# Stage order of the second-norm step in the mixer schedule, and the TensorE handoff from the gate transposes to the gate products

A Trainium2 kernel in raw Bass, reviewed for correctness before it was run.

## The reference

~~~python
import jax, jax.numpy as jnp
from jax import lax
import numpy as np
D_MODEL = 1024
BATCH = 1
SEQ = 512
DEPTH = 1
HEAD_DIM = 64
ATT_Q_HEADS = 8
ATT_KV_HEADS = 2
ATT_GROUP = ATT_Q_HEADS // ATT_KV_HEADS
WINDOW = 128
ROPE_THETA = 10000.0
SGU_HEADS = 8
SGU_CHUNK = 128
ATT_WIDTH = ATT_Q_HEADS * HEAD_DIM
KV_WIDTH = ATT_KV_HEADS * HEAD_DIM
SGU_WIDTH = SGU_HEADS * HEAD_DIM
MIX_WIDTH = ATT_WIDTH + SGU_WIDTH
IN_COLS = ATT_WIDTH + 2 * KV_WIDTH + 2 * SGU_WIDTH
SPLITS = (ATT_WIDTH, ATT_WIDTH + KV_WIDTH, ATT_WIDTH + 2 * KV_WIDTH,
          ATT_WIDTH + 2 * KV_WIDTH + SGU_WIDTH)
PEER_HEADS = 8
PEER_N_KEYS = 128
PEER_N_EXPERTS = PEER_N_KEYS * PEER_N_KEYS
PEER_TOPK = 16
PEER_QDIM = 256
PEER_TOKEN_BLOCK = 128
EPS = 1e-6
kernel_name = "hybrid_sgu_swa_sink_peer_block"
def rms_norm(x, g):
    xf = x.astype(jnp.float32)
    y = xf * lax.rsqrt(jnp.mean(xf * xf, axis=-1, keepdims=True) + EPS)
    return (y * g.astype(jnp.float32)).astype(x.dtype)
def layer_norm(x, g, b):
    xf = x.astype(jnp.float32)
    mu = jnp.mean(xf, axis=-1, keepdims=True)
    var = jnp.mean(jnp.square(xf - mu), axis=-1, keepdims=True)
    y = (xf - mu) * lax.rsqrt(var + EPS) * g.astype(jnp.float32) + b.astype(jnp.float32)
    return y.astype(x.dtype)
def rope(x, pos):
    half = HEAD_DIM // 2
    inv = ROPE_THETA ** (-jnp.arange(half, dtype=jnp.float32) / half)
    ang = pos.astype(jnp.float32)[:, None] * inv[None, :]
    cos = jnp.cos(ang)[None, :, None, :]
    sin = jnp.sin(ang)[None, :, None, :]
    xf = x.astype(jnp.float32)
    x1, x2 = xf[..., :half], xf[..., half:]
    out = jnp.concatenate([x1 * cos - x2 * sin, x2 * cos + x1 * sin], axis=-1)
    return out.astype(x.dtype)
def sliding_window_attention(q, k, v, sinks):
    B, S = q.shape[0], q.shape[1]
    nb = S // WINDOW
    qb = q.reshape(B, nb, WINDOW, ATT_KV_HEADS, ATT_GROUP, HEAD_DIM)
    kb = k.reshape(B, nb, WINDOW, ATT_KV_HEADS, HEAD_DIM)
    vb = v.reshape(B, nb, WINDOW, ATT_KV_HEADS, HEAD_DIM)
    pad = ((0, 0), (1, 0), (0, 0), (0, 0), (0, 0))
    kcat = jnp.concatenate([jnp.pad(kb[:, :-1], pad), kb], axis=2)
    vcat = jnp.concatenate([jnp.pad(vb[:, :-1], pad), vb], axis=2)
    s = jnp.einsum('bnqhgd,bnkhd->bnhgqk', qb, kcat,
                   preferred_element_type=jnp.float32) * (HEAD_DIM ** -0.5)
    blk = jnp.arange(nb)[:, None, None] * WINDOW
    qpos = blk + jnp.arange(WINDOW)[None, :, None]
    kpos = blk - WINDOW + jnp.arange(2 * WINDOW)[None, None, :]
    diff = qpos - kpos
    valid = (diff >= 0) & (diff < WINDOW) & (kpos >= 0)
    s = jnp.where(valid[None, :, None, None, :, :], s, -jnp.inf)
    sink = sinks.astype(jnp.float32).reshape(ATT_KV_HEADS, ATT_GROUP)[None, None, :, :, None, None]
    m = jnp.maximum(jnp.max(s, axis=-1, keepdims=True), sink)
    p = jnp.exp(s - m)
    p = p / (jnp.sum(p, axis=-1, keepdims=True) + jnp.exp(sink - m))
    o = jnp.einsum('bnhgqk,bnkhd->bnqhgd', p.astype(v.dtype), vcat)
    return o.reshape(B, S, ATT_WIDTH).astype(q.dtype)
def chunked_spatial_gating(u, v, w_s, b_s, ln_g, ln_b):
    B, S = u.shape[0], u.shape[1]
    nc = S // SGU_CHUNK
    vn = layer_norm(v, ln_g, ln_b)
    vc = vn.reshape(B, nc, SGU_CHUNK, SGU_HEADS, HEAD_DIM)
    causal = jnp.tril(jnp.ones((SGU_CHUNK, SGU_CHUNK), dtype=bool))
    w = jnp.where(causal[None], w_s, 0).astype(v.dtype)
    mixed = jnp.einsum('hts,bcshd->bcthd', w, vc) + b_s.T.astype(v.dtype)[None, None, :, :, None]
    return (u * mixed.reshape(u.shape)).reshape(B, S, SGU_WIDTH)
def hybrid_mixer(h, w_in, w_s, b_s, sgu_ln_g, sgu_ln_b, sinks, g_att_out, g_sgu_out, w_out):
    B, S, _ = h.shape
    proj = h @ w_in
    q, k, v, u_s, v_s = jnp.split(proj, SPLITS, axis=-1)
    pos = jnp.arange(S)
    q = rope(q.reshape(B, S, ATT_Q_HEADS, HEAD_DIM), pos)
    k = rope(k.reshape(B, S, ATT_KV_HEADS, HEAD_DIM), pos)
    v = v.reshape(B, S, ATT_KV_HEADS, HEAD_DIM)
    att = sliding_window_attention(q, k, v, sinks)
    u_s = jax.nn.gelu(u_s, approximate=False).reshape(B, S, SGU_HEADS, HEAD_DIM)
    v_s = jax.nn.gelu(v_s, approximate=False).reshape(B, S, SGU_HEADS, HEAD_DIM)
    sgu = chunked_spatial_gating(u_s, v_s, w_s, b_s, sgu_ln_g, sgu_ln_b)
    y = jnp.concatenate([rms_norm(att, g_att_out), rms_norm(sgu, g_sgu_out)], axis=-1)
    return y @ w_out
def peer_ffn(h, w_query, sub_keys, expert_down, expert_up):
    B, S, D = h.shape
    T = B * S
    ht = h.reshape(T, D)
    q = (ht @ w_query).reshape(T, PEER_HEADS, 2, PEER_QDIM // 2)
    sc = jnp.einsum('thpd,hpnd->thpn', q, sub_keys, preferred_element_type=jnp.float32)
    sub_s, sub_i = lax.top_k(sc, PEER_TOPK)
    cand_s = sub_s[:, :, 0, :, None] + sub_s[:, :, 1, None, :]
    cand_i = sub_i[:, :, 0, :, None] * PEER_N_KEYS + sub_i[:, :, 1, None, :]
    top_s, top_j = lax.top_k(cand_s.reshape(T, PEER_HEADS, PEER_TOPK * PEER_TOPK), PEER_TOPK)
    experts = jnp.take_along_axis(cand_i.reshape(T, PEER_HEADS, PEER_TOPK * PEER_TOPK), top_j, axis=-1)
    gates = jax.nn.softmax(top_s, axis=-1)
    nblk = T // PEER_TOKEN_BLOCK
    HK = PEER_HEADS * PEER_TOPK
    def block(args):
        xb, eb, gb = args
        u = jnp.take(expert_down, eb, axis=0)
        a = jax.nn.gelu(jnp.einsum('tkd,td->tk', u, xb), approximate=False)
        w = jnp.take(expert_up, eb, axis=0)
        return jnp.einsum('tk,tkd->td', gb * a, w)
    out = lax.map(block, (ht.reshape(nblk, PEER_TOKEN_BLOCK, D),
                          experts.reshape(nblk, PEER_TOKEN_BLOCK, HK),
                          gates.reshape(nblk, PEER_TOKEN_BLOCK, HK).astype(h.dtype)))
    return out.reshape(B, S, D)
def setup_inputs(seed: int = 0) -> dict:
    key = jax.random.key(seed)
    ks = jax.random.split(key, 24)
    f32 = jnp.float32
    L, D = DEPTH, D_MODEL
    nrm = lambda k, shape, s: jax.random.normal(k, shape, f32) * s
    gain = lambda k, shape: 1.0 + 0.05 * jax.random.normal(k, shape, f32)
    return {
        "x": jax.random.normal(ks[0], (BATCH, SEQ, D), f32),
        "c": jax.random.normal(ks[1], (BATCH, D), f32),
        "w_ada": nrm(ks[2], (L, D, 6 * D), 0.5 * D ** -0.5),
        "b_ada": nrm(ks[3], (L, 6 * D), 0.02),
        "g_pre_mix": gain(ks[4], (L, D)),
        "g_post_mix": gain(ks[5], (L, D)),
        "g_pre_ffn": gain(ks[6], (L, D)),
        "g_post_ffn": gain(ks[7], (L, D)),
        "w_in": nrm(ks[8], (L, D, IN_COLS), D ** -0.5),
        "w_s": nrm(ks[9], (L, SGU_HEADS, SGU_CHUNK, SGU_CHUNK), SGU_CHUNK ** -0.5),
        "b_s": 1.0 + nrm(ks[10], (L, SGU_HEADS, SGU_CHUNK), 0.02),
        "sgu_ln_g": gain(ks[11], (L, SGU_HEADS, HEAD_DIM)),
        "sgu_ln_b": nrm(ks[12], (L, SGU_HEADS, HEAD_DIM), 0.02),
        "sinks": nrm(ks[13], (L, ATT_Q_HEADS), 0.5),
        "g_att_out": gain(ks[14], (L, ATT_WIDTH)),
        "g_sgu_out": gain(ks[15], (L, SGU_WIDTH)),
        "w_out": nrm(ks[16], (L, MIX_WIDTH, D), MIX_WIDTH ** -0.5),
        "w_query": nrm(ks[17], (L, D, PEER_HEADS * PEER_QDIM), D ** -0.5),
        "sub_keys": nrm(ks[18], (L, PEER_HEADS, 2, PEER_N_KEYS, PEER_QDIM // 2), (PEER_QDIM // 2) ** -0.5),
        "expert_down": nrm(ks[19], (L, PEER_N_EXPERTS, D), D ** -0.5),
        "expert_up": nrm(ks[20], (L, PEER_N_EXPERTS, D), PEER_HEADS ** -0.5),
    }
def reference(x, c, w_ada, b_ada, g_pre_mix, g_post_mix, g_pre_ffn, g_post_ffn,
              w_in, w_s, b_s, sgu_ln_g, sgu_ln_b, sinks, g_att_out, g_sgu_out, w_out,
              w_query, sub_keys, expert_down, expert_up):
    c_act = jax.nn.silu(c)
    for l in range(DEPTH):
        mod = c_act @ w_ada[l] + b_ada[l]
        sh1, sc1, gt1, sh2, sc2, gt2 = [m[:, None, :] for m in jnp.split(mod, 6, axis=-1)]
        h = rms_norm(x, g_pre_mix[l]) * (1.0 + sc1) + sh1
        y = hybrid_mixer(h, w_in[l], w_s[l], b_s[l], sgu_ln_g[l], sgu_ln_b[l], sinks[l],
                         g_att_out[l], g_sgu_out[l], w_out[l])
        x = x + gt1 * rms_norm(y, g_post_mix[l])
        h = rms_norm(x, g_pre_ffn[l]) * (1.0 + sc2) + sh2
        y = peer_ffn(h, w_query[l], sub_keys[l], expert_down[l], expert_up[l])
        x = x + gt2 * rms_norm(y, g_post_ffn[l])
    return x
_drawn_inputs = setup_inputs
def setup_inputs(seed=0):
    import zlib
    import numpy as np
    out = dict(_drawn_inputs(seed))
    spreads = {}
    factors = {'g_post_ffn': 4.131, 'b_s': 3.058, 'sgu_ln_b': 3.895, 'sinks': 7.413}
    for name, (base, spread) in spreads.items():
        noise = np.random.default_rng([zlib.crc32(name.encode()), seed]).standard_normal(out[name].shape)
        drawn = base * np.exp(spread * noise) if base else spread * noise
        out[name] = __import__('jax').numpy.asarray(drawn.astype(out[name].dtype))
    for name, factor in factors.items():
        out[name] = (out[name] * factor).astype(out[name].dtype)
    return out
~~~

## The kernel before

This version passed the check below.

Parts that the change does not touch are left out, as marked.

~~~python
from contextlib import ExitStack
import numpy as np
import concourse.bass as bass
from concourse import mybir
from concourse.alu_op_type import AluOpType as ALU
F32 = mybir.dt.float32
BF16 = mybir.dt.bfloat16
U32 = mybir.dt.uint32
ACT = mybir.ActivationFunctionType
AX_X = mybir.AxisListType.X
P = 128
D, SEQ = 1024, 512
NB = SEQ // P
KD = D // P
HD = 64
QH, KVH = 8, 2
GROUP = QH // KVH
SGU_H = 8
ATT_W, KV_W, SGU_W = QH * HD, KVH * HD, SGU_H * HD
IN_COLS = ATT_W + 2 * KV_W + 2 * SGU_W
TK_IN_W = {NB - 2: (0, 1), NB - 1: (4, 5)}
PROJ = [(0, ATT_W), (ATT_W, 2 * KV_W), (ATT_W + 2 * KV_W, SGU_W), (ATT_W + 2 * KV_W + SGU_W, SGU_W)]
PH, TOPK, NKEY = 8, 16, 128
HP = PH * 2
DENSE_B = 2
DT = DENSE_B * P
GATHER_B = NB - DENSE_B
UNITS = GATHER_B * PH
TILES = NKEY
TILES_UNIT = TILES // UNITS
QUARTERS = 4
QUNITS = UNITS // QUARTERS
GT2_PIECES = 4
QT = TILES // QUARTERS
BATCH = 8
SHARE = 4
BATCHES = DT // BATCH
assert BATCHES == QUNITS * TILES_UNIT
TRING = 4
EPS = 1e-6
MASKED = -1e30
REMOVED = -3e38
RING = 4
PARTS = TOPK // RING
WRING = 6
ADA_CHUNKS = 6 * KD
SH1, SC1, GT1, SH2, SC2, GT2 = range(6)
COL_C, COL_BADA, COL_G1, COL_G2, COL_GOUT, N_COLS = 0, 8, 56, 64, 72, 80
def steps():
    out = [("N", 0), ("ADA_COL", SH1), ("ADA_COL", SC1)]
    for s in range(NB):
        out.append(("T", s))
        if s >= 1:
            out.append(("S1", s - 1))
        if s >= 3:
            out.append(("F2", s - 3))
        if s + 1 < NB:
            out.append(("N", s + 1))
        if s >= 1:
            out.append(("LN", s - 1))
        out.append(("P", s))
        if s == 0:
            out.append(("ADA_ROW", GT1))
        if s == 1:
            out += [("ADA_COL", SH2), ("ADA_COL", SC2)]
        if s >= 1:
            out += [("S2", s - 1), ("G", s - 1)]
        if s >= 2:
            out.append(("W", s - 2))
        if s >= 1:
            out.append(("O", s - 1))
        if s >= 2:
            out += [("W2", s - 2), ("F1", s - 2)]
    a, z = NB - 2, NB - 1
    out += [("S1", z), ("F2", a - 1), ("Q", 0), ("LN", z), ("S2", z), ("G", z), ("W", a), ("O", z), ("W2", a), ("F1", a),
            ("TK", 2), ("Q", 1), ("TK", 3), ("F2", a), ("W", z), ("W2", z), ("F1", z), ("Q", 2), ("TK", 6), ("F2", z),
            ("Q", 3)] + [("TK", n) for n in range(7, DENSE_B * PH)]
    out += [("Q", 4 + g) for g in range(4)] + [("TURN", 0), ("ADA_ROW", GT2)]
    return out
def bank_turns(names):
    return {name: (n % 2, n // 2) for n, name in enumerate(names)}
def matmul_uses():
    out = []
    for stage, b in steps():
        if stage in ("ADA_COL", "ADA_ROW"):
            out += [("ada", b, half) for half in range(2)]
        elif stage == "P":
            out += [("proj", b, c) for c in range(len(PROJ))]
        elif stage == "W":
            out += [("y", b, half) for half in range(2)]
        elif stage == "Q":
            out += [("query", 4 * b + j) for j in range(4)] + [("score", b, tb) for tb in range(2)]
    return bank_turns(out)
def chunk_signals(mm_uses):
    out, counted = [], 0
    for stage, b in steps():
        if stage in ("ADA_COL", "ADA_ROW"):
            for half in range(2):
                for m in range(4):
                    if m < 3:
                        counted += 1
                        out.append((None, counted))
                    else:
                        out.append(mm_uses["ada", b, half])
        elif stage == "Q":
            out += [mm_uses["query", 4 * b + j] for j in range(4)]
    return out
def transpose_uses():
    out = []
    for stage, b in steps():
        if stage == "T":
            out += [("x", b, half) for half in range(2)]
        elif stage == "S1":
            out += [("q", b), ("k", b)]
        elif stage == "O":
            out += [("prob", b, g, j) for g in range(KVH) for j in range(2)]
        elif stage == "W":
            out += [("mix", b, half) for half in range(2)]
        elif stage == "F2":
            out += [("ffn", b, half) for half in range(2)]
    out += [("h2", b, half) for b in range(DENSE_B, NB) for half in range(2)]
    out += [("onehot", 0), ("onehot", 1)]
    return bank_turns(out)
def hybrid_block(nc, x, cols, rows, w_ada, w_in, w_s, b_s, sinks, w_out, w_query, keys, down, up,
                 down_tiles, cos_tab, sin_tab, masks, ident_in, iota_in, out):
    MM, TR = matmul_uses(), transpose_uses()
    x1_dram = nc.dram_tensor("x1_kept", (NB, P, D), F32, kind="Internal").ap()
    with ExitStack() as ctx:
        def sb(name, shape, dt=F32):
            return ctx.enter_context(nc.sbuf_tensor(name, shape, dt))
        def psum(name, shape):
            return ctx.enter_context(nc.psum_tensor(name, shape, F32))
        def sem(name):
            return ctx.enter_context(nc.semaphore(name))
        W = sb("W", [P, KD * IN_COLS + KD * D])
        win_sb = W[:, 0:KD * IN_COLS].rearrange("p (k n) -> p k n", k=KD)
        wout_sb = W[:, KD * IN_COLS:KD * (IN_COLS + D)].rearrange("p (k n) -> p k n", k=KD)
        w_at = [0]
        def from_w(n):
            w_at[0] += n
            return W[:, w_at[0] - n:w_at[0]]
        cand = from_w(TOPK * TOPK)
        best_d = from_w(DT).rearrange("p (u k) -> p u k", k=TOPK)
        key_s2 = from_w(2 * P).rearrange("p (a n) -> p a n", a=2)
        key_s = from_w(2 * P).rearrange("p (a n) -> p a n", a=2)
        onehot = from_w(2 * TOPK * TOPK).rearrange("p (a j) -> p a j", j=TOPK)
        chosen = from_w(2 * DT)
        gates_d = from_w(DT)
        index = from_w(UNITS * TOPK).bitcast(U32)
        gates = from_w(UNITS * TOPK)
# ... lines 151 to 180 left out
        WORK = 15488
# ... lines 182 to 263 left out
        tr_full = [sem(f"tr_full{i}") for i in range(2)]
        tr_free = [sem(f"tr_free{i}") for i in range(2)]
        c_rows_ready = sem("c_rows_ready")
        c_ready = sem("c_ready")
# ... lines 268 to 364 left out
        N_CONSTS = 13
        block = ctx.enter_context(nc.Block())
        @block.sync
        def _(sp):
            USED = chunk_signals(MM)
# ... lines 370 to 442 left out
        def _(pool):
# ... lines 444 to 449 left out
            for stage, b in steps():
                if stage == "N":
                    rsqrt(x_ms, x_rs, b + 1, st[:, 0:1])
                elif stage == "LN":
                    rsqrt(var_ready, var_rs, b + 1, stat[:, 3], SGU_H)
                elif stage == "O":
                    rsqrt(mix_ms, mix_rs, b + 1, st[:, 2:4], 2)
                elif stage == "W2":
                    rsqrt(y_ms, y_rs, b + 1, st[:, 6:7])
                elif stage == "F1":
                    rsqrt(x1_ms, x1_rs, b + 1, st[:, 8:9])
            pool.wait_ge(mixer_pe, 1)
# ... lines 462 to 485 left out
        def _(act):
# ... lines 487 to 489 left out
            def scale_shift(key, out_of, gain_of, shift_of, done):
                bank, turn = TR[key]
                act.wait_ge(tr_full[bank], turn + 1)
                for j in range(4):
# ... lines 494 to 498 left out
                link(last)
                act.sem_inc(tr_free[bank], 1)
                act.sem_inc(done, 1)
            def query(group):
# ... lines 503 to 520 left out
            def h2_rows(b):
                for part in range(2):
                    bank, turn = TR["h2", b, part]
                    act.wait_ge(tr_full[bank], turn + 1)
                    link(nc.scalar.activation(h2[:, b % 2, part * 512:(part + 1) * 512], tr[:, bank, :], ACT.Copy))
                    act.sem_inc(tr_free[bank], 1)
                act.sem_inc(h2_ready, 1)
            def gate_softmax(unit):
# ... lines 529 to 531 left out
            for stage, b in steps():
                if stage == "N":
                    act.wait_ge(x_in, 16 * (b + 1))
                    if b:
                        bank, turn = TR["x", b - 1, 1]
                        act.wait_ge(tr_full[bank], turn + 1)
                        act.wait_ge(x_ms, b)
# ... lines 539 to 541 left out
                elif stage == "T":
                    act.wait_ge(mod_ready, 2)
                    scale_shift(("x", b, 1), lambda k: actT[:, k],
                                lambda k: mod[:, KD + k:KD + k + 1], lambda k: mod[:, k:k + 1], actT_act)
                elif stage == "S1":
                    bank, turn = TR["k", b]
                    act.wait_ge(tr_full[bank], turn + 1)
                    link(nc.scalar.activation(kT[:, :, b * P:(b + 1) * P],
                                              tr[:, bank, 0:2 * P].rearrange("p (g n) -> p g n", g=2), ACT.Copy))
                    act.sem_inc(tr_free[bank], 1)
                    act.sem_inc(kT_ready, 1)
                elif stage == "P":
# ... lines 554 to 566 left out
                    act.sem_inc(vg_ready, 1)
                elif stage == "S2":
                    for g in range(KVH):
                        act.wait_ge(bias_ready, 2 * b + g + 1)
# ... lines 571 to 584 left out
                elif stage == "O":
                    for g in range(KVH):
                        bank, turn = TR["prob", b, g, 0]
                        act.wait_ge(tr_full[bank], turn + 1)
                        link(nc.scalar.activation(pT[:, 0], tr[:, bank, :].rearrange("p (h n) -> p h n", h=GROUP),
                                                  ACT.Copy))
                        act.sem_inc(tr_free[bank], 1)
                        act.sem_inc(pT_act, 1)
                    act.wait_ge(sgu_ready, b + 1)
# ... lines 594 to 599 left out
                    nc.scalar.activation(yn[:, 512:1024], u_sb[:, b % 2], ACT.Copy,
                                         scale=st[:, 3:4]).then_inc(mix_ready, 1)
                elif stage == "F1":
                    act.wait_ge(x1_ready, b + 1)
                    nc.scalar.activation(junk, x_sb[:, b], ACT.Square, accum_out=st[:, 9:10]).then_inc(x1_squared, 1)
                    act.wait_ge(x1_rs, b + 1)
                    nc.scalar.activation(xn2, x_sb[:, b], ACT.Copy, scale=st[:, 8:9]).then_inc(xn2_ready, 1)
                elif stage == "F2":
                    act.wait_ge(mod_ready, 4)
                    scale_shift(("ffn", b, 1), lambda k: h2T[:, b // 2, k, (b % 2) * P:(b % 2 + 1) * P],
# ... lines 610 to 614 left out
                elif stage == "TURN":
# ... lines 616 to 620 left out
                    gate_softmax(0)
                if (stage, b) == ("F2", NB - 1):
                    act.sem_inc(mixer_act, 1)
            def second_key_rows(n, side, tokens):
# ... lines 625 to 699 left out
        def _(dve):
            link = linker(dve, dve_chain)
            V = nc.vector
# ... lines 703 to 711 left out
            def scale_shift(key, out_of, gain_of, shift_of, done):
                bank, turn = TR[key]
                dve.wait_ge(tr_full[bank], turn + 1)
                for j in range(4):
# ... lines 716 to 719 left out
                link(last)
                dve.sem_inc(tr_free[bank], 1)
                dve.sem_inc(done, 1)
            def ada_col(v):
# ... lines 724 to 791 left out
            def chosen_keys(target):
# ... lines 793 to 796 left out
                dve.drain()
                V.tensor_tensor(onehot, iota[:, 0:TOPK].unsqueeze(1).broadcast_to([P, 2 * TOPK, TOPK]),
                                pos_f[:].rearrange("p a k -> p (a k)").unsqueeze(2).broadcast_to([P, 2 * TOPK, TOPK]),
                                ALU.is_equal)
                dve.drain()
                hot4 = onehot.rearrange("p (a k) j -> p a k j", a=2)
                V.tensor_tensor(hot4, hot4, top_f[:].unsqueeze(2).broadcast_to([P, 2, TOPK, TOPK]), ALU.mult)
                dve.drain()
# ... lines 805 to 835 left out
            def transposed_gates():
                for n, (target, width) in enumerate(((chosen, 4 * P), (gates_d, 2 * P))):
                    bank, turn = TR["onehot", n]
                    dve.wait_ge(tr_full[bank], turn + 1)
                    link(V.tensor_copy(target, tr[:, bank, 0:width]))
                    dve.sem_inc(tr_free[bank], 1)
            def split_gates():
                V.tensor_copy(gate_rest, gates_d)
# ... lines 844 to 850 left out
            for stage, b in steps():
# ... lines 852 to 873 left out
                elif stage == "P":
# ... lines 875 to 885 left out
                    dve.sem_inc(rope_ready, 1)
                elif stage == "LN":
                    dve.wait_ge(vg_ready, b + 1)
                    if b >= 2:
# ... lines 890 to 903 left out
                    V.tensor_tensor(vn, vn, ln_rows[:, 1], ALU.add).then_inc(vn_ready, 1)
                elif stage == "S1":
                    bank, turn = TR["q", b]
                    dve.wait_ge(tr_full[bank], turn + 1)
                    link(V.tensor_copy(qT.rearrange("p a n -> p (a n)"), tr[:, bank, :]))
                    dve.sem_inc(tr_free[bank], 1)
                    dve.sem_inc(qT_ready, 1)
                elif stage == "S2":
                    for g in range(KVH):
                        dve.wait_ge(sc_full, 2 * b + g + 1)
# ... lines 914 to 938 left out
                elif stage == "W":
                    scale_shift(("mix", b, 0), lambda k: actT[:, k],
                                lambda k: col[:, COL_GOUT + k:COL_GOUT + k + 1], None, actT_dve)
                    for n in TK_IN_W.get(b, ()):
                        top_dense(n)
                elif stage == "W2":
                    dve.wait_ge(y_squared, b + 1)
                    link(V.tensor_tensor(st[:, 7:8], st[:, 4:5], st[:, 5:6], ALU.add))
# ... lines 947 to 956 left out
                elif stage == "O":
                    for g in range(KVH):
                        bank, turn = TR["prob", b, g, 1]
                        dve.wait_ge(tr_full[bank], turn + 1)
                        link(V.tensor_copy(pT[:, 1].rearrange("p h n -> p (h n)"), tr[:, bank, :]))
                        dve.sem_inc(tr_free[bank], 1)
                        dve.sem_inc(pT_dve, 1)
                        t = soft[:, g]
# ... lines 965 to 978 left out
                    mean_square(mix_squared, mix_ms, b + 1, st[:, 10:12], st[:, 2:4], 2, SGU_W)
                elif stage == "F1":
                    mean_square(x1_squared, x1_ms, b + 1, st[:, 9:10], st[:, 8:9], 1, D)
                elif stage == "F2":
                    scale_shift(("ffn", b, 0), lambda k: h2T[:, b // 2, k, (b % 2) * P:(b % 2 + 1) * P],
                                lambda k: mod[:, 3 * KD + k:3 * KD + k + 1],
                                lambda k: mod[:, 2 * KD + k:2 * KD + k + 1], h2T_dve)
                elif stage == "TK":
                    top_dense(b)
                if (stage, b) == ("F2", NB - 1):
                    dve.sem_inc(mixer_dve, 1)
                    dve.wait_ge(mixer_pe, 1)
# ... lines 991 to 1081 left out
            link(V.reciprocal(soft_d[:, 0, 8:10], soft_d[:, 0, 6:8]))
            dve.wait_ge(x1_dense_in, 16 * DENSE_B)
            for b in range(DENSE_B):
                for half in range(2):
                    c_ = slice(half * 512, (half + 1) * 512)
                    last = V.scalar_tensor_tensor(down_ring[:, b, c_], y_bank[b][half],
                                                  soft_d[:, 0, 8 + b:9 + b], gain2[:, c_], ALU.mult, ALU.mult)
                link(last)
                V.tensor_tensor(x1_dense[:, b], x1_dense[:, b], down_ring[:, b], ALU.add).then_inc(dense_out, 1)
        @block.tensor
        def _(pe):
            T = nc.tensor
            chunks = [0]
            n_actT = [0]
            def fill(uses, free, key):
                bank, turn = uses[key]
                if turn:
                    pe.wait_ge(free[bank], turn)
                return bank
            def chunk():
                n = chunks[0]
                chunks[0] += 1
                pe.wait_ge(chunk_in[n % WRING], 16 * (n // WRING + 1))
                return wring[:, n % WRING]
            def transpose4(key, source):
                bank = fill(TR, tr_free, key)
                for j in range(4):
                    last = T.transpose(tr[:, bank, j * P:(j + 1) * P], source(j), ident[:])
                last.then_inc(tr_full[bank], 1)
            def actT_in():
                n_actT[0] += 1
                pe.wait_ge(actT_dve, n_actT[0])
                pe.wait_ge(actT_act, n_actT[0])
            def query(group):
                half, g = group // 4, group % 4
                if g == 0:
                    pe.wait_ge(h2T_dve, DENSE_B if half == 0 else NB)
                    pe.wait_ge(h2T_act, DENSE_B if half == 0 else NB)
                    pe.wait_ge(keys_in, 16)
                for j in range(4):
                    key = ("query", 4 * group + j)
                    bank = fill(MM, mm_free, key)
                    w = chunk()
                    for k in range(KD):
                        last = T.matmul(mm[:, bank, 0:2 * P], w[:, k], h2T[:, half, k], start=(k == 0), stop=(k == KD - 1))
                    last.then_inc(mm_full[bank], 1)
                pe.wait_ge(qhT_ready, group + 1)
                for tb in range(2):
                    bank = fill(MM, mm_free, ("score", group, tb))
                    for j in range(4):
                        last = T.matmul(mm[:, bank, j * P:(j + 1) * P], qhT[:, group % 2, j, tb * P:(tb + 1) * P],
                                        keys_sb[:, 4 * g + j], start=True, stop=True)
                    last.then_inc(mm_full[bank], 1)
            def modulation(v, m, left):
                bank, turn = MM["ada", v, m // 4]
                if m % 4 == 0:
                    fill(MM, mm_free, ("ada", v, m // 4))
                w = chunk()
                for k in range(KD):
                    last = T.matmul(mm[:, bank, m % 4 * P:(m % 4 + 1) * P], left[:, k], w[:, k],
                                    start=(k == 0), stop=(k == KD - 1))
                last.then_inc(chunk_used if m % 4 < 3 else mm_full[bank], 1)
            def turn_to_experts():
                for b in range(DENSE_B, NB):
                    for part in range(2):
                        transpose4(("h2", b, part), lambda j: h2T[:, 1, 4 * part + j, (b % 2) * P:(b % 2 + 1) * P])
                bank, turn = TR["h2", NB - 1, 1]
                pe.wait_ge(tr_full[bank], turn + 1)
                pe.sem_inc(h2T_used, 1)
                pe.wait_ge(chosen_ready, 1)
                transpose4(("onehot", 0), lambda j: chosen[:, j * P:(j + 1) * P])
                bank = fill(TR, tr_free, ("onehot", 1))
                for j in range(2):
                    last = T.transpose(tr[:, bank, j * P:(j + 1) * P], gates_d[:, j * P:(j + 1) * P], ident[:])
                last.then_inc(tr_full[bank], 1)
                for n in range(2):
                    bank, turn = TR["onehot", n]
                    pe.wait_ge(tr_free[bank], turn + 1)
            pe.wait_ge(consts_in, 16 * N_CONSTS)
            for stage, b in steps():
                if stage == "ADA_ROW" and b == GT2:
                    continue
                if stage in ("ADA_COL", "ADA_ROW"):
                    pe.wait_ge(c_rows_ready, 1)
                    for m in range(KD):
                        modulation(b, m, c_rows)
                elif stage == "T":
                    pe.wait_ge(xn_ready, b + 1)
                    for half in range(2):
                        transpose4(("x", b, half), lambda j: xn[:, (4 * half + j) * P:(4 * half + j + 1) * P])
                elif stage == "P":
                    actT_in()
                    for c, (first, n) in enumerate(PROJ):
                        if b == 0:
                            pe.wait_ge(win_in[c], 16)
                        bank = fill(MM, mm_free, ("proj", b, c))
                        for k in range(KD):
                            last = T.matmul(mm[:, bank, 0:n], actT[:, k], win_sb[:, k, first:first + n],
                                            start=(k == 0), stop=(k == KD - 1))
                        last.then_inc(mm_full[bank], 1)
                elif stage == "S1":
                    pe.wait_ge(rope_ready, b + 1)
                    transpose4(("q", b), lambda j: q_rot[:, j * P:(j + 1) * P])
                    bank = fill(TR, tr_free, ("k", b))
                    for g in range(KVH):
                        last = T.transpose(tr[:, bank, g * P:(g + 1) * P],
                                           k_dup[:, g].rearrange("p r d -> p (r d)"), ident[:])
                    last.then_inc(tr_full[bank], 1)
                elif stage == "S2":
                    pe.wait_ge(qT_ready, b + 1)
                    pe.wait_ge(kT_ready, b + 1)
                    first = max(b - 1, 0)
                    off = 0 if b else P
                    for g in range(KVH):
                        if 2 * b + g:
                            pe.wait_ge(sc_free, 2 * b + g)
                        for h in range(GROUP):
                            head = g * GROUP + h
                            rows_ = slice(HD * (head % 2), HD * (head % 2) + HD)
                            last = T.matmul(sc[:, h % 2, (h // 2) * 2 * P + off:(h // 2 + 1) * 2 * P],
                                            qT[rows_, head // 2], kT[rows_, g, first * P:(b + 1) * P],
                                            start=True, stop=True)
                        last.then_inc(sc_full, 1)
                elif stage == "G":
                    pe.wait_ge(vn_ready, b + 1)
                    if b == 0:
                        pe.wait_ge(wsT_ready, 1)
                    else:
                        pe.wait_ge(sgu_free, b)
                    for h in range(SGU_H):
                        last = T.matmul(sgu_ps[:, h * HD:(h + 1) * HD], wsT[:, h], vn[:, h * HD:(h + 1) * HD],
                                        start=True, stop=True)
                    last.then_inc(sgu_full, 1)
                elif stage == "W":
                    pe.wait_ge(mix_ready, b + 1)
                    for half in range(2):
                        transpose4(("mix", b, half), lambda j: yn[:, (4 * half + j) * P:(4 * half + j + 1) * P])
                    actT_in()
                    pe.wait_ge(wout_in, 16)
                    for half in range(2):
                        bank = fill(MM, mm_free, ("y", b, half))
                        for k in range(KD):
                            last = T.matmul(mm[:, bank, :], actT[:, k], wout_sb[:, k, half * 512:(half + 1) * 512],
                                            start=(k == 0), stop=(k == KD - 1))
                        last.then_inc(mm_full[bank], 1)
                elif stage == "O":
                    for g in range(KVH):
                        pe.wait_ge(exp_ready, 2 * b + g + 1)
                        for j in range(2):
                            transpose4(("prob", b, g, j),
                                       lambda h: probs[g][:, (2 * h + j) * P:(2 * h + j + 1) * P])
                        pe.wait_ge(pT_act, 2 * b + g + 1)
                        pe.wait_ge(pT_dve, 2 * b + g + 1)
                        if g == 0 and b:
                            pe.wait_ge(att_free, b)
                        for h in range(GROUP):
                            head = g * GROUP + h
                            for j in range(2):
                                last = T.matmul(att_ps[:, head * HD:(head + 1) * HD], pT[:, j, h],
                                                v_all[:, max(b - 1 + j, 0), g * HD:(g + 1) * HD],
                                                start=(j == 0), stop=(j == 1))
                    last.then_inc(att_full, 1)
                elif stage == "F2":
                    pe.wait_ge(xn2_ready, b + 1)
                    for half in range(2):
                        transpose4(("ffn", b, half), lambda j: xn2[:, (4 * half + j) * P:(4 * half + j + 1) * P])
                elif stage == "Q":
                    query(b)
                elif stage == "TURN":
                    turn_to_experts()
                if (stage, b) == ("F2", NB - 1):
                    bank, turn = TR["ffn", NB - 1, 1]
                    pe.wait_ge(tr_full[bank], turn + 1)
                    pe.sem_inc(mixer_pe, 1)
            def gate_products(n, side):
                pe.wait_ge(hot_i_ready, n + 1)
                pe.wait_ge(hot_j_ready, n + 2)
                pe.wait_ge(gate_stored, n + 1)
                for t in range(BATCH):
                    for part in range(3):
                        last = T.matmul(tr[:, side, t * QT:(t + 1) * QT], hot_j[:, side, t], hot_i[:, side, part, t],
                                        start=(part == 0), stop=(part == 2))
                last.then_inc(gate_full, 1)
            def tile_products(slot, arrived, bank):
                pe.wait_ge(tile_down_in[slot], arrived)
                for k in range(KD):
                    last = T.matmul(mm[:, bank, 0:DT], tile_down[slot][:, k], h2T[:, 0, k],
                                    start=(k == 0), stop=(k == KD - 1))
                last.then_inc(act_full, 1)
            def tile_sums(unit, t):
                slot = t % TRING
                pe.wait_ge(weights_ready, unit * TILES_UNIT + t + 1)
                pe.wait_ge(tile_up_in[slot], unit * (16 * TILES_UNIT // TRING) + 16 * (t // TRING + 1))
                for b in range(DENSE_B):
                    for half in range(2):
                        last = T.matmul(y_bank[b][half], weights[:, slot, b * P:(b + 1) * P],
                                        tile_up[slot][:, half * 512:(half + 1) * 512], start=False, stop=False,
                                        skip_group_check=True)
                last.then_inc(tile_done, 1)
            def experts(q, i, ahead):
                unit = i + q * QUNITS
                for t in range(TILES_UNIT):
                    if t < ahead:
                        pe.wait_ge(tile_gelu, unit * TILES_UNIT + t + 1)
                        nxt = t + 2
                        tile_products(nxt % TRING,
                                      unit * (16 * TILES_UNIT // TRING) + 16 * (nxt // TRING + 1), t % 2)
                    if q < QUARTERS - 1:
                        gate_products(i * TILES_UNIT + (t + (q + 1) * BATCHES), t % 2)
                    tile_sums(unit, t)
            pe.sem_inc(act_full, TRING)
            pe.sem_inc(tile_done, TRING)
            pe.wait_ge(sc_free, KVH * NB)
            pe.wait_ge(att_free, NB)
            pe.wait_ge(sgu_free, NB)
            pe.sem_inc(gate_full, 2)
            pe.sem_inc(gate_stored, 2)
            pe.wait_ge(c_rows_ready, 2)
            for piece in range(GT2_PIECES):
                for m in range(piece * KD // GT2_PIECES, (piece + 1) * KD // GT2_PIECES):
                    modulation(GT2, m, c_rows2)
                with pe.Fori(0, BATCHES // 4 // GT2_PIECES, 1) as i:
                    for m in range(4):
                        gate_products(i * 4 + (m + piece * BATCHES // GT2_PIECES), m % 2)
            for bank in range(2):
                pe.wait_ge(mm_free[bank], len([1 for b_, _ in MM.values() if b_ == bank]))
            pe.wait_ge(zeros_ready, 1)
            for b in range(DENSE_B):
                for half in range(2):
                    T.matmul(y_bank[b][half], zeros, h2T[:, 0, 0:2].rearrange("p k n -> p (k n)"),
                             start=True, stop=False, skip_group_check=True)
            for n in range(2):
                tile_products(n, 16, n)
            for b in range(GATHER_B):
                for q in (2 * b, 2 * b + 1):
                    with pe.Fori(0, QUNITS - q % 2, 1) as i:
                        experts(q, i, TILES_UNIT)
                experts(q, QUNITS - 1, TILES_UNIT if b < GATHER_B - 1 else TILES_UNIT - 2)
def kernel(x, c, w_ada, b_ada, g_pre_mix, g_post_mix, g_pre_ffn, g_post_ffn, w_in, w_s, b_s, sgu_ln_g,
           sgu_ln_b, sinks, g_att_out, g_sgu_out, w_out, w_query, sub_keys, expert_down, expert_up):
    import concourse.bacc as bacc
    from concourse.bass_utils import run_bass_kernel_spmd
    f = lambda a: np.ascontiguousarray(np.asarray(a))
    def columns(v):
        return f(v).reshape(-1, P).T
    def chunks(w):
        w = f(w)
        return np.ascontiguousarray(w.reshape(KD, P, -1, P).transpose(2, 1, 0, 3))
    half = HD // 2
    inv = np.float32(10000.0) ** (-np.arange(half, dtype=np.float32) / np.float32(half))
    ang = np.arange(SEQ, dtype=np.float32)[:, None] * inv[None, :]
    cos, sin = np.cos(ang), np.sin(ang)
    by_block = lambda t: np.ascontiguousarray(t.reshape(NB, P, HD).transpose(1, 0, 2), dtype=np.float32)
    q, s = np.arange(P)[:, None], np.arange(P)[None, :]
    masks = np.concatenate([
        (q <= s).astype(np.float32),
        np.where(s > q, 0.0, MASKED).astype(np.float32),
        np.where(s <= q, 0.0, MASKED).astype(np.float32),
    ], axis=1)
    mod_rows = f(b_ada)[0].reshape(6, D)
    arrays = {
        "x": f(x)[0],
        "cols": np.ascontiguousarray(np.concatenate([
            columns(f(c)[0]), columns(f(b_ada)[0]), columns(f(g_pre_mix)[0]), columns(f(g_pre_ffn)[0]),
            columns(f(g_att_out)[0]), columns(f(g_sgu_out)[0])], axis=1)),
        "rows": np.concatenate([mod_rows[GT1], f(g_post_mix)[0], mod_rows[GT2], f(g_post_ffn)[0],
                                f(sgu_ln_g)[0].reshape(-1), f(sgu_ln_b)[0].reshape(-1)]),
        "w_ada": chunks(f(w_ada)[0]),
        "w_in": f(w_in)[0],
        "w_s": np.ascontiguousarray(f(w_s)[0].transpose(2, 0, 1)),
        "b_s": np.ascontiguousarray(f(b_s)[0].T),
        "sinks": np.ascontiguousarray(f(sinks)[0].reshape(KVH, 2, 2).transpose(0, 2, 1).reshape(-1)),
        "w_out": f(w_out)[0],
        "w_query": chunks(f(w_query)[0]),
        "keys": np.ascontiguousarray(f(sub_keys)[0].reshape(HP, NKEY, P).transpose(2, 0, 1)),
        "down": f(expert_down)[0],
        "up": f(expert_up)[0],
        "down_tiles": np.ascontiguousarray(f(expert_down)[0].reshape(TILES, P, KD, P).transpose(0, 3, 2, 1)),
        "cos_tab": by_block(np.concatenate([cos, cos], axis=1)),
        "sin_tab": by_block(np.concatenate([-sin, sin], axis=1)),
        "masks": masks,
        "ident_in": np.eye(P, dtype=np.float32),
        "iota_in": np.ascontiguousarray(np.broadcast_to(np.arange(P, dtype=np.float32), (P, P))),
    }
    nc = bacc.Bacc("TRN2", target_bir_lowering=False, num_devices=1)
    aps = [nc.dram_tensor(f"in_{n}", a.shape, mybir.dt.from_np(a.dtype), kind="ExternalInput").ap()
           for n, a in arrays.items()]
    out = nc.dram_tensor("out_0", (SEQ, D), F32, kind="ExternalOutput").ap()
    hybrid_block(nc, *aps, out)
    r = run_bass_kernel_spmd(nc, [{f"in_{n}": a for n, a in arrays.items()}], core_ids=[0])
    return r.results[0]["out_0"].reshape(1, SEQ, D)
~~~

## The change

The change shortens two stalls in the fused block. In the stage list, `F1` (the norm of the updated residual) is issued after the next block's `T`, so that ScalarE and VectorE free the transpose banks for that block before they start the norm's chain through the other engines. At the turn to the expert phase, TensorE no longer waits at once for VectorE to empty the two one-hot transpose banks. It runs the first two chunks of the last modulation row first and takes the wait just before the gate products reuse those banks.

~~~diff
--- before.py
+++ after.py
@@ -49,8 +49,10 @@
 def steps():
     out = [("N", 0), ("ADA_COL", SH1), ("ADA_COL", SC1)]
     for s in range(NB):
         out.append(("T", s))
+        if s >= 3:
+            out.append(("F1", s - 3))
         if s >= 1:
             out.append(("S1", s - 1))
         if s >= 3:
             out.append(("F2", s - 3))
@@ -69,11 +71,11 @@
             out.append(("W", s - 2))
         if s >= 1:
             out.append(("O", s - 1))
         if s >= 2:
-            out += [("W2", s - 2), ("F1", s - 2)]
+            out.append(("W2", s - 2))
     a, z = NB - 2, NB - 1
-    out += [("S1", z), ("F2", a - 1), ("Q", 0), ("LN", z), ("S2", z), ("G", z), ("W", a), ("O", z), ("W2", a), ("F1", a),
+    out += [("F1", a - 1), ("S1", z), ("F2", a - 1), ("Q", 0), ("LN", z), ("S2", z), ("G", z), ("W", a), ("O", z), ("W2", a), ("F1", a),
             ("TK", 2), ("Q", 1), ("TK", 3), ("F2", a), ("W", z), ("W2", z), ("F1", z), ("Q", 2), ("TK", 6), ("F2", z),
             ("Q", 3)] + [("TK", n) for n in range(7, DENSE_B * PH)]
     out += [("Q", 4 + g) for g in range(4)] + [("TURN", 0), ("ADA_ROW", GT2)]
     return out
@@ -1153,11 +1155,8 @@
                 bank = fill(TR, tr_free, ("onehot", 1))
                 for j in range(2):
                     last = T.transpose(tr[:, bank, j * P:(j + 1) * P], gates_d[:, j * P:(j + 1) * P], ident[:])
                 last.then_inc(tr_full[bank], 1)
-                for n in range(2):
-                    bank, turn = TR["onehot", n]
-                    pe.wait_ge(tr_free[bank], turn + 1)
             pe.wait_ge(consts_in, 16 * N_CONSTS)
             for stage, b in steps():
                 if stage == "ADA_ROW" and b == GT2:
                     continue
@@ -1299,8 +1298,12 @@
             pe.wait_ge(c_rows_ready, 2)
             for piece in range(GT2_PIECES):
                 for m in range(piece * KD // GT2_PIECES, (piece + 1) * KD // GT2_PIECES):
                     modulation(GT2, m, c_rows2)
+                if piece == 0:
+                    for n in range(2):
+                        bank, turn = TR["onehot", n]
+                        pe.wait_ge(tr_free[bank], turn + 1)
                 with pe.Fori(0, BATCHES // 4 // GT2_PIECES, 1) as i:
                     for m in range(4):
                         gate_products(i * 4 + (m + piece * BATCHES // GT2_PIECES), m % 2)
             for bank in range(2):
~~~

## The check

The check is the build for the chip, then a run in the instruction-level simulator with its race detector on. The run must end, and the outputs must be finite and agree with the reference within bounds. The ways it can end:

A. it passes
B. a data race: two accesses to the same memory (SBUF, PSUM or DRAM) that nothing orders, a PSUM bank conflict among them
C. a semaphore race: a wait that different increments can meet, or an increment or clear that is not ordered with a wait and can change what the wait sees
D. deadlock or hang: instructions wait on each other for ever, whether the build finds the cycle, the simulator stops, or the run times out
E. NaN or inf turns up in an output or on the way
F. wrong values: finite, but they differ from the reference by more than the check allows
G. a read of memory that was never written or still holds another tile's data, or an access out of bounds
H. the build refuses the kernel: no space, an operand or instruction that the hardware rules do not allow, or a check of the builder such as low-precision accumulation
I. the chip stops the program with an error

## The review, before the run

**What really moves in `steps()`.** `F1` was emitted at the end of trips s=2 and s=3. It is now emitted after `T` in trip s=3, and `("F1", a - 1)` opens the tail. Blocks 0, 1, 2 and 3 still appear once each. For block 1 the order is unchanged, because nothing lies between the loop's last `W2` and the tail's first entry. The only real swap is `F1(0)` with `T(3)`.

- **Bank numbering.** `transpose_uses`, `matmul_uses` and `chunk_signals` ignore `F1`, so every `TR`, `MM` and chunk number is unchanged.
- **GpSimd.** It handles N, LN, O, W2 and F1. `T` is not among them, so its order is identical.
- **TensorE.** It has no `F1` branch. `F2(0)` waits `xn2_ready`, and `F1(0)` still precedes `S1(2)` and `F2(0)` on ScalarE and VectorE.
- **Cycle check.** ScalarE `T(3)` needs `tr_full` for `("x", 3, 1)`. TensorE needs `xn_ready` 4, which comes from `N(3)` in trip s=2. `F1(0)` then goes ScalarE Square, VectorE `mean_square`, GpSimd rsqrt, ScalarE copy, with each engine already past `T(3)` where it has one. There is no cycle.
- **`actT` reuse.** `T(3)` overwrites `actT` after `W(0)` read it. The order comes from `tr_full` of transposes that follow the `W(0)` matmuls in TensorE program order, not from `F1`.
- **`xn2`, `st[:, 8:10]`, `junk`.** `F1(1)` still follows `F2(0)` on ScalarE, whose `scale_shift` waits for the transposes that read `xn2`. No visible Square falls between `F1(0)` and `F2(0)`.

**The moved `tr_free` wait.** There are 52 transpose uses before the one-hot pair: 8 x, 8 q/k, 16 prob, 8 mix, 8 ffn, 4 h2. The pair therefore takes banks 0 and 1 at turn 26, and the wait is `tr_free >= 27` on each. `gate_products` writes `tr[:, side]` without `fill`, so this wait must precede the first one. It does, under `if piece == 0` ahead of the first `Fori`. Later pieces follow in program order. Without the wait, TensorE would write a bank VectorE is reading, which is the collision described on the Trainium skill's PSUM page.

The work now ahead of the wait is `modulation(GT2, 0..1)`. It reads `c_rows2` and `wring` and writes `mm` bank 0. `GT2` half 0 is use 82, turn 41, and `fill` waits for `mm_free[0]` to reach 41. That release comes from the last query's scores. It does not touch `tr`, `chosen` or `gates_d`. Nothing VectorE needs for `transposed_gates` is behind these matmuls, since it waits only for `tr_full`. No new cycle appears.

**Releases that now fire earlier.** `act_full` +4, `tile_done` +4, `gate_full` +2 and `gate_stored` +2 no longer follow the copies into `chosen` and `gates_d`. Older TensorE reads are known complete through `pe.wait_ge(tr_full[bank], turn + 1)` on `("h2", NB - 1, 1)`, and older key selection through `chosen_ready`. What may still be in flight includes the one-hot transposes (reading `chosen`, `gates_d`, `ident`) and VectorE's two copies. `chosen` and `gates_d` have their own bump-allocated parts of `W`, so tile loads should not land on them.

**Least trusted place.** `second_key_rows` on ScalarE, not shown, presumably reads the transposed `chosen`. If it were ordered after VectorE only through `gate_full`, the removed wait would expose a race. The offset in `pe.wait_ge(hot_j_ready, n + 2)`, against `n + 1` for `hot_i_ready`, suggests an initial signal on that semaphore that could cover readiness. A builder on VectorE is covered by the `link` around each of the two copies, which makes VectorE wait for it.

**Counts.** There are 32 batches: 4 pieces × 2 trips × 4. `GT2` uses 2 chunks per piece. The first `gate_stored >= 1` is met by TensorE's own +2, and the storing engine increments only after a gate product. Shapes, dtypes and arithmetic are unchanged, so numerics are as before.

A 0.77, B 0.11, C 0.02, D 0.04, E 0.01, F 0.02, G 0.01, H 0.01, I 0.01

Forecast: A

## The result

The version passed the check.

## Which parts matter

Each of these was run through the same check:

- the change without its part at lines 53 to 53 (from `if s >= 1:`) of the kernel before: deadlocked ("DeadlockException: Deadlock detected! / simulate(): machine quiescent with 23 timeline(s) still parked — deadlock: /   core 0 I-153: parked on SemWait { wait: SyncWait { sync_type: semaphore, id: 117, ant_name: Some("mm_full1"), wait_mode: sem_ge_imm, wait_value: Some(14), wait_reg: None }, receive_overhead_ns: 0 }")
- the change without its part at lines 1157 to 1159 (from `for n in range(2):`) of the kernel before: passed the check
- the change without its part at lines 1303 to 1303 (from `with pe.Fori(0, BATCHES // 4 // GT2_PIECES, 1) as i:`) of the kernel before: passed the check

## Why

**The stage list.** Per-engine order is what keeps this half safe. In the new list `F1(0)` comes from `out.append(("F1", s - 3))` in trip s=3, and `F1(1)` comes from `("F1", a - 1)` at the head of the tail. Each block still has one `F1`, ahead of its `F2`. `transpose_uses` and `matmul_uses` have no `F1` branch, so every bank and turn stays as it was.

GpSimd has no `T` branch and TensorE has no `F1` branch. Among the engines whose stage loops are printed, the real swap, `F1(0)` with `T(3)`, therefore changes only ScalarE and VectorE. TensorE's `T(3)` waits for `xn_ready`, which comes from `N(3)` one trip earlier, so neither engine waits at `T(3)` on something behind it.

**The slip that breaks it.** One run left out the new `F1` line while the old one stayed deleted, so `F1(0)` is never emitted. It deadlocked. The order in trip s=3 then becomes:

- TensorE: `T(3)`, `S1(2)`, `F2(0)`, then `P(3)`. `F2(0)` begins with `pe.wait_ge(xn2_ready, b + 1)`, which is 1.
- ScalarE: `T(3)`, `S1(2)`, `F2(0)`, then `P(3)`, and only in the tail `F1(1)`, now the first stage to raise `xn2_ready`. Its `F2(0)` waits for `mod_ready` and then for `tr_full` of `("ffn", 0, 1)`.

TensorE at `F2(0)` waits for ScalarE's later `F1(1)`. ScalarE is held before it, at its own `F2(0)`, by transposes that TensorE has not issued.

The printed waiter is `mm_full1` at 14, and it fits this. Matmul uses 0 to 23 are `SH1` and `SC1` (4), `P(0)` (4), `GT1` (2), `P(1)` (4), `SH2` and `SC2` (4), `P(2)` (4) and `W(0)` (2). `P(3)` takes uses 24 to 27. Use 27 is bank 1, turn 13, so 14 is the last projection of `P(3)`, which lies behind TensorE's blocked `F2(0)`. The message does not name the waiting engine. It is one of 23 parked timelines, and since its signal lies behind the blocked `F2(0)`, it is a consequence rather than the cycle itself.

**The one-hot transpose banks.** `transposed_gates` on VectorE reads `tr` banks 0 and 1, and `gate_products` on TensorE then writes `tr[:, side, ...]` without `fill`. The moved wait, `pe.wait_ge(tr_free[bank], turn + 1)` under `if piece == 0`, stands before the first `Fori` and asks for 27 on each bank.

The runs show that this wait carries no weight in the check. With the old wait kept as well, the kernel passed. With the new wait left out and the old one already deleted, it also passed, with the race detector on. Some other order therefore exists.

The likely one is `pe.wait_ge(hot_i_ready, n + 1)` inside `gate_products`. The right operand `hot_i` has three parts, which suggests that it is built from the pieces made by `split_gates`. That function starts with `V.tensor_copy(gate_rest, gates_d)`, and `gates_d` is the target of the second bank copy. If so, a ready `hot_i` implies that both copies are done. The lines that raise `hot_i_ready` are left out above, so this path is an inference.

**The four releases.** `act_full`, `tile_done`, `gate_full` and `gate_stored` can be raised by TensorE before the copies have finished in the new version. They are equally early in the run without the new wait, and both passed. No consumer that the simulator reached depended on the old wait for its order.

**Not settled.** Whether the change saves time is not run. A version without both the `tr_free` and the `hot_i_ready` waits is not run.

## On a chip

The Trainium skill's PSUM page says the chip does not arbitrate when TensorE writes a bank and quadrant that VectorE reads; it raises an error and corrupts data. The passes show that the handoff of the two `tr` banks is ordered in the simulator, and no run on a chip is shown. The time the change is meant to save is also unmeasured.

## The review in hindsight

The forecast was right. The step that decided the stage half was the check that "Blocks 0, 1, 2 and 3 still appear once each" and that `F1(0)` still precedes `F2(0)` on ScalarE and VectorE. The run without the new `F1` line shows that this was a property to check, since losing one `F1` deadlocks.

The review has one real flaw: "Without the wait, TensorE would write a bank VectorE is reading". The run with no `tr_free` wait before the gate products passed, so the moved wait is redundant in this check. The review took the lack of `fill` in `gate_products` to mean that nothing else ordered the banks.

The first line of that function, `pe.wait_ge(hot_i_ready, n + 1)`, together with `V.tensor_copy(gate_rest, gates_d)`, pointed to a data dependency that probably covers both copies. The review mentions `hot_i_ready` only to compare its offset with that of `hot_j_ready`. It did not follow what must be written before `hot_i` exists.

Its least trusted place, a consumer on ScalarE reached through the earlier releases, was a fair doubt given the omitted lines, and the passing runs closed it for the simulator.

## What to carry to other kernels

When a stage moves in a shared schedule list, count its occurrences per block and check on every engine that it still precedes its consumer; here one lost `F1` left ScalarE's own `F2(0)` ahead of the next stage that raises `xn2_ready`, which TensorE's `F2(0)` waits for, and the kernel deadlocked. When a wait is moved or removed, list the other waits before the protected access and follow what their signals depend on before calling it necessary or redundant. A kernel that passes with a wait left out shows that this wait was not the only order in that run, but not which other line supplies it.
